# A change to a kernel

A Trainium2 kernel in Tile. Each change is traced through the code before it is run; then its result is given, and at the end why.

## The inputs

From the reference program:

~~~python
D_MODEL = 1024
BATCH = 1
SEQ = 512
DEPTH = 1
CTX_LEN = 256
GRID_W = 64
N_MOD = 6
EPS = 1e-6
GLA_HEADS = 4
GLA_DK = 64
GLA_DV = 128
GLA_LR = 16
GLA_TAU = 16.0
GLA_CHUNK = 64
ML_HEADS = 4
ML_DH = 128
ML_CHUNK = 64
CONV_K = 3
N_GROUPS = 4
EXP_PER_GROUP = 8
N_EXPERTS = N_GROUPS * EXP_PER_GROUP
TOP_K = 2
D_EXPERT = 512
MOE_BLOCK = 128
GLA_QK_W = GLA_HEADS * GLA_DK
GLA_V_W = GLA_HEADS * GLA_DV
ML_W = ML_HEADS * ML_DH
MIX_W = GLA_V_W + ML_W
IN_SPLITS = (GLA_QK_W, GLA_QK_W, GLA_V_W, GLA_V_W, 2 * GLA_LR, 2 * ML_W, ML_W, ML_W, 2 * ML_HEADS, 2 * ML_HEADS)
IN_W = sum(IN_SPLITS)
DEPTH_2 = 2
BRANCH_W = D_MODEL // 2
N_BRANCH = 3
NSA_HEADS = 8
NSA_GROUPS = 2
NSA_HPG = NSA_HEADS // NSA_GROUPS
NSA_DH = BRANCH_W // NSA_HEADS
NSA_KV = NSA_GROUPS * NSA_DH
CMP_BLOCK = 32
CMP_STRIDE = 16
CMP_HIDDEN = 2 * NSA_DH
SEL_BLOCK = 64
SEL_TOPK = 8
WINDOW = 512
Q_BLOCK = 128
RET_HEADS = 4
RET_DV = BRANCH_W // RET_HEADS
RET_DK = RET_DV // 2
RET_CHUNK = 128
def setup_inputs(seed=0):
    out = dict(first_inputs(seed))
    for name, value in second_inputs(seed + 1).items():
        if name != "x":
            out[name + "_2"] = value
    return out
def setup_inputs(seed=0):
    import zlib
    import numpy as np
    out = dict(_drawn_inputs(seed))
    spreads = {}
    factors = {'ml_conv_b': 4.129,
     'ml_i_b': 64.0,
     'router_group_b': 3.158,
     'router_expert_b': 2.828,
     'cmp_pe_k_2': 4.204,
     'ret_gn_2': 2.921,
     'conv_b_2': 3.265,
     'conv_ln_b_2': 6.395}
    for name, (base, spread) in spreads.items():
        noise = np.random.default_rng([zlib.crc32(name.encode()), seed]).standard_normal(out[name].shape)
        drawn = base * np.exp(spread * noise) if base else spread * noise
        out[name] = jnp.asarray(drawn.astype(out[name].dtype))
    for name, factor in factors.items():
        out[name] = (out[name] * factor).astype(out[name].dtype)
    return out
~~~

## The kernel

This version passes the check below. Parts that the changes do not touch are left out, as marked.

~~~python
import itertools
import math
from contextlib import ExitStack
import numpy as np
import concourse.bass as bass
import concourse.tile as tile
from concourse import mybir
from concourse.bass import ds
from concourse._compat import with_exitstack
from concourse.masks import make_identity
F32 = mybir.dt.float32
F32R = mybir.dt.float32r
I32 = mybir.dt.int32
AF = mybir.ActivationFunctionType
OP = mybir.AluOpType
PSUM = bass.MemoryType.PSUM
DRAM = bass.MemoryType.DRAM
EPS = 1e-6
T = 512
TC = 256
TA = T + TC
NEG = -1e30
WF = ["gq0", "gq1", "misc", "gk0", "gk1"] + [f"m{a}{t}" for t in range(4) for a in "kq"]
# ... lines 24 to 33 stand in the diff
def bc(ap, pos, n):
    a = [list(x) for x in ap.ap]
    a.insert(pos, [0, n])
    return bass.AP(tensor=ap.tensor, offset=ap.offset, ap=a)
def make_env(ctx, tc):
    k = K()
    k.tc, k.nc = tc, tc.nc
    nc = k.nc
    k.ctx = ctx
    k.cst = ctx.enter_context(tc.tile_pool(name="cst", bufs=1))
# ... lines 44 to 46 left out
    k.ident = k.cst.tile([128, 128], F32, name="ident")
    make_identity(nc, k.ident)
    k.ones = k.cst.tile([128, 128], F32, name="ones")
    nc.vector.memset(k.ones, 1.0)
# ... lines 51 to 55 left out
def acc(k, shape, name="acc", tag="acc"):
    return k.ps.tile(shape, F32, name=name, tag=tag, bufs=k.pbufs[tag])
def mix(k, shape, name, tag="mix"):
    return k.ps.tile(shape, F32, name=name, tag=tag, bufs=k.pbufs[tag])
def psum_pool(k, es, name, **bufs):
    k.ps = es.enter_context(k.tc.tile_pool(name=name, bufs=1, space=PSUM))
    k.pbufs = bufs
def wtile(k, shape, name, tag):
    n = k.wn[tag]
    k.wn[tag] += 1
# ... lines 66 to 72 stand in the diff
    hi, lo = wtile(k, shape, "hi_" + name, "whi"), wtile(k, shape, "lo_" + name, "wlo")
    nc.scalar.copy(hi, raw)
    nc.vector.tensor_tensor(lo, raw, hi.bitcast(F32), op=OP.subtract)
    return hi, lo
def mm3(k, out, a_hi, a_lo, b_hi, b_lo, start, stop, skip=False):
    mm = k.nc.tensor.matmul
# ... lines 79 to 85 stand in the diff
def gemm_fm(k, w, streams):
    out = []
    for h, n in streams:
        o = acc(k, [128, n], name="fmo")
        nk = len(h[0])
        for kk in range(nk):
            mm3(k, o, w[0][:, kk, :], w[1][:, kk, :], h[0][kk], h[1][kk], kk == 0, kk == nk - 1)
        out.append(o)
    return out
def rstd_cols(k, out, ss, n, invn):
    nc = k.nc
    nc.vector.tensor_scalar(out, ss, invn, EPS, op0=OP.mult, op1=OP.add)
    done = 0
    while done < n:
# ... lines 100 to 122 stand in the diff
    for name, n in [("ada_b", 48), ("norm1", 8), ("norm2", 8), ("fnorm", 8), ("up_b", 4), ("cw", 72), ("cb", 8),
                    ("nmix", 16), ("nmlp", 16), ("nfin", 8), ("dwb", 8), ("lng", 8), ("lnb", 8), ("dww", 248)]:
        VEC[name] = (off, n)
        off += n
    return off
NVEC = _vec_layout()
CONST = {}
def _const_layout():
    off = 0
    for name, n in [("maskF", 128), ("maskR", 128), ("tri", 128), ("desc8", 8), ("m1", 1), ("part", 1), ("exp3", 96),
                    ("k3", 96), ("sel4", 2), ("scan", TA)]:
# ... lines 134 to 137 left out
def _consts():
    c = np.zeros((128, NCONST), np.float32)
    def put(name, a):
        o, n = CONST[name]
        c[:a.shape[0], o:o + n] = a.reshape(a.shape[0], n)
    s, t = np.mgrid[:128, :128]
    same = (s // 64) == (t // 64)
    put("maskF", (same & (s <= t)).astype(np.float32))
    put("maskR", (same & (s >= t)).astype(np.float32))
    j = np.arange(TA)
    put("scan", np.where(np.arange(128)[:, None] < 64, j % 64 != 0, j % 64 != 63).astype(np.float32))
# ... lines 149 to 157 left out
def _consts2():
    parts = []
    off = 0
    def put(name, a):
        nonlocal off
        f = np.zeros((128, a.shape[1]), np.float32)
# ... lines 164 to 192 left out
    kk, n = w.shape
# ... lines 194 to 197 left out
def _layout(i):
# ... lines 199 to 208 left out
    gq, gk, gv, gg, glr, mqk, mv, mo, mi, mf = [w[:, p[a]:p[a + 1]] for a in range(10)]
# ... lines 210 to 215 left out
    vec = np.zeros((128, NVEC), np.float32)
# ... lines 217 to 239 left out
    up = np.zeros((32, 4, 128), np.float32)
    u = i["gla_up_w"][0].reshape(2, 16, 4, 64)
    up[:16, :, :64] = u[0]
    up[16:, :, 64:] = u[1]
    d["up"] = up
    d["ifb"] = np.ascontiguousarray(np.stack([i["ml_i_b"][0].reshape(8), i["ml_f_b"][0].reshape(8)], 1))
    d["rows"] = np.concatenate([i["gla_norm_g"][0], i["ml_norm_g"][0], i["router_group_b"][0],
# ... lines 247 to 256 left out
    for l in range(2):
        w = i["w_in_2"][l]
        q, kc, vc, ks, vs, kw, vw, gn, qr, kr, vr, gr, ca, cb, mg = [w[:, p[a]:p[a + 1]] for a in range(15)]
        f2.append(_chunks(np.concatenate([kc, vc, ks, kw, q, qr, kr, ca, cb, mg], 1), 128))
        t2.append(_kchunks(np.concatenate([vr, gr], 1)))
        g2.append(np.concatenate([vs, vw, gn], 1).reshape(2, 4, 128, 280).transpose(0, 2, 1, 3))
    d["winf2"], d["wint2"], d["wvsw2"] = np.stack(f2), np.stack(t2), np.ascontiguousarray(np.stack(g2))
    d["rel"] = i["rel_table_2"]
    pe = np.stack([i[f"cmp_pe_{n}_2"].reshape(2, 2, 16, 64).transpose(0, 3, 1, 2) for n in "kv"], 1)
    d["pe2"] = np.concatenate([pe, pe], 2)
    d["cw1"] = np.ascontiguousarray(np.stack([i[f"cmp_w1_{n}_2"].reshape(2, 2, 16, 64, 128).transpose(0, 1, 3, 2, 4)
                                              .reshape(2, 128, 16, 128) for n in "kv"], 1))
# ... lines 269 to 274 left out
                         for l in range(2)])
    return d
def vec(k, name, a=0, n=None):
    o, m = VEC[name]
    n = m if n is None else n
    return k.vec[:, o + a:o + a + n]
# ... lines 281 to 301 stand in the diff
    rs = k.sp.tile([128, 4], F32, name="hrs_" + tag, tag="hrs", bufs=2)
    nc.vector.tensor_reduce(rs, sq, axis=mybir.AxisListType.X, op=OP.add)
    rstd_cols(k, rs, rs, 4, 1.0 / 128)
    for i in range(4):
        g = G[i][:, h * 128:(h + 1) * 128]
        nc.vector.scalar_tensor_tensor(g, o[:, i, :], rs[:, i:i + 1], g, op0=OP.mult, op1=OP.mult)
class GemmQueue:
    def __init__(self):
        self.items, self.done, self.it = [], set(), self._run()
    def add(self, name, load, mm, evac):
        self.items.append((name, load, mm, evac))
    def _run(self):
        w, pos = None, 0
        while pos < len(self.items):
# ... lines 316 to 320 left out
            yield from mm(w)
# ... lines 322 to 332 left out
def weave(q, name, fill, *streams):
    live = [[g, 0.0, c] for g, c in streams]
    f = 0.0
    while live or name not in q.done:
        best = min(live, key=lambda s: s[1] / s[2]) if live else None
        if name not in q.done and (best is None or f / fill <= best[1] / best[2]):
            f += q.step()
            continue
        try:
# ... lines 342 to 358 stand in the diff
    B3 = B.rearrange("p (c s) -> p c s", s=64)
    be = k.sp.tile([128, 12], F32, name=f"be{h}", tag="be", bufs=2)
    nc.vector.tensor_copy(be[0:64], B3[0:64, :, 63])
    nc.vector.tensor_copy(be[64:128], B3[64:128, :, 0])
    k2 = U(k, [128, TA], f"k2{h}")
    q2 = U(k, [128, T], f"q2{h}")
    for d in range(2):
        nc.vector.tensor_copy(k2[64 * d:64 * d + 64], kp[h // 2][hh:hh + 64])
        nc.scalar.copy(q2[64 * d:64 * d + 64], qp[h // 2][hh:hh + 64])
    yield 1.0
    de = U(k, [128, 12, 64], f"de{h}")
    tt(de, bc(be, 2, 64), B3, op=OP.subtract)
# ... lines 371 to 378 stand in the diff
    for a, n in ((0, 4), (4, 2)):
        pt = mix(k, [128, n, 128], f"ket{h}{a}")
        for j in range(n):
            nc.tensor.transpose(pt[:, j, :], de2[:, (a + j) * 128:(a + j + 1) * 128], k.ident)
        nc.scalar.copy(ke[:, a:a + n, :], pt)
    yield 0.7
    kv = []
# ... lines 386 to 392 stand in the diff
        P = slice(64 * d, 64 * d + 64)
        order = list(range(12)) if d == 0 else [3, 2, 1, 0] + list(range(11, 3, -1))
        prev = None
        for s in range(11):
            c = order[s]
            slot = (5 + s if d == 0 else 2 - s) if s < 3 else (s - 3 if d == 0 else 10 - s)
            src = kv[c][P, :]
            if prev is None:
                nc.vector.tensor_copy(S[P, slot, :], src)
            else:
                stt(S[P, slot, :], S[P, prev, :], be[P, c:c + 1], src, op0=OP.mult, op1=OP.add)
            prev = slot
        yield 1.0
# ... lines 406 to 413 stand in the diff
    at = U(k, [128, 4, 128], f"at{h}")
    ar = U(k, [128, 4, 128], f"ar{h}")
    for j in range(2):
# ... lines 417 to 423 stand in the diff
        yield 0.9
    tt(at, at, ar, op=OP.add)
    o = mix(k, [128, 4, 128], f"go{h}")
    for i in range(4):
        mm(o[:, i, :], lhsT=at[:, i, :], rhs=gv[h][:, 2 + i, :], start=True, stop=False)
        for j in range(2):
# ... lines 430 to 436 stand in the diff
    tt = nc.vector.tensor_tensor
    r = K()
    u = r.u = pool.tile([128, 6, 16], F32, name="u_tm")
    r.fl = pool.tile([128, 4, 16], F32, name="fl_tm")
    r.MH = pool.tile([128, T], F32R, name="MH")
    r.c = pool.tile([128, 2, 8, 4], F32, name="cb")
# ... lines 443 to 445 left out
    idn = k.ident
# ... lines 447 to 453 left out
    lf, ir = R1[64:72], R2[64:72]
    Ms = [R2[0:8], R2[32:40]]
    for d in range(2):
        F = U(k, [72, TA], f"F{d}")[64:72]
        ur = U(k, [72, TA], f"ur{d}")[64:72]
        M = Ms[d]
        q = slice(32 * d, 32 * d + 8)
        def v(t, sl):
            return t[:, sl] if d == 0 else t[:, sl][:, ::-1]
        ini = 0.0
        for sl in (slice(0, TC), slice(TC, TA)):
            nc.vector.tensor_tensor_scan(v(F, sl), v(lf, sl), v(lf, sl), ini, op0=OP.add, op1=OP.bypass)
            ini = F[:, TC - 1:TC] if d == 0 else F[:, 0:1]
        tt(ur, ir, F, op=OP.subtract)
        ini = 0.0
        for sl in (slice(0, TC), slice(TC, TA)):
            nc.vector.tensor_tensor_scan(v(M, sl), v(ur, sl), v(ur, sl), ini, op0=OP.max, op1=OP.max)
            ini = M[:, TC - 1:TC] if d == 0 else M[:, 0:1]
# ... lines 472 to 495 left out
        cols = slice(12 * d, 12 * d + 4)
# ... lines 497 to 503 left out
def mlstm_scores(k, h, mk, mq, r):
    nc = k.nc
    mm, tt, stt = nc.tensor.matmul, nc.vector.tensor_tensor, nc.vector.scalar_tensor_tensor
    scale = 128.0 ** -0.5
# ... lines 508 to 513 left out
    for d in range(2):
        row = d * 4 + h
        Mb = acc(k, [128, T], f"Mb{h}{d}")
        p = slice(64 * d, 64 * d + 40)
        mm(Mb, lhsT=r.sel[p, row:row + 1].to_broadcast([40, 128]), rhs=r.MH[p], start=True, stop=True)
        w = k.mp[0].tile([128, 4, 128], F32, name=f"w{h}{d}", tag="w", bufs=4)
        e = k.mp[1].tile([128, T], F32, name=f"qe{h}{d}", tag="qe", bufs=4)
        for i in range(4):
            sl = slice(128 * i, 128 * i + 128)
# ... lines 523 to 528 left out
        stt(e, e, scale, mq[h], op0=OP.mult, op1=OP.mult)
        stt(w, ps, scale, w, op0=OP.mult, op1=OP.mult)
# ... lines 531 to 534 left out
def mlstm_head(k, h, mk, mv, r, G, between):
    nc = k.nc
    mm, tt, stt = nc.tensor.matmul, nc.vector.tensor_tensor, nc.vector.scalar_tensor_tensor
# ... lines 538 to 540 left out
    for i in range(6):
        nc.tensor.transpose(pt[i // 4][:, i % 4, :], mk[h][:, 128 * i:128 * i + 128], k.ident)
    for d in range(2):
        kw = k.mp[0].tile([128, 5, 128], F32, name=f"kw{h}{d}", tag="kw", bufs=3)
        for n, i in enumerate((0, 1, 2, 3, 4) if d == 0 else (0, 1, 5, 4, 3)):
            src, c = pt[i // 4][:, i % 4, :], r.kw[:, d, n, h:h + 1]
            if d == 0:
                nc.scalar.activation(kw[:, n, :], src, AF.Copy, scale=c)
            else:
                nc.vector.tensor_scalar(kw[:, n, :], src, c, None, op0=OP.mult)
        KW.append(kw)
    yield 0.7
    yield from between
    for d in range(2):
        row = d * 4 + h
        st = k.mp[1].tile([128, 4, 129], F32, name=f"st{h}{d}", tag="st", bufs=3)
        for j in range(2):
            p = mix(k, [128, 2, 129], f"kv{h}{d}{j}")
            for a in range(2):
# ... lines 560 to 563 left out
                if n == 0:
                    nc.scalar.copy(st[:, 0, :], p[:, 0, :])
                else:
                    stt(st[:, n, :], st[:, n - 1, :], r.dec[:, d, row, n - 1:n], p[:, a, :], op0=OP.mult, op1=OP.add)
                yield 0.5
        ST.append(st)
    y = U(k, [128, 4, 128], f"my{h}")
    for i in range(4):
# ... lines 572 to 575 left out
               stop=True)
        n = k.sp.tile([128, 2], F32, name=f"mr{h}{i}", tag="mr", bufs=4)
        for d in range(2):
            c = 12 * d + h
            nc.vector.tensor_scalar(n[:, d:d + 1], o[:, d, 128:129], -1.0, r.fl[:, i, c:c + 1], op0=OP.mult, op1=OP.max)
        tt(n, n, o[:, :, 128], op=OP.max)
        nc.vector.reciprocal(n, n)
# ... lines 583 to 589 stand in the diff
    mm, tt, stt = nc.tensor.matmul, nc.vector.tensor_tensor, nc.vector.scalar_tensor_tensor
    k.vec = k.cst.tile([128, NVEC], F32, name="vec")
    k.con = k.cst.tile([128, CONST["scan"][0]], F32, name="con")
    k.moe_es = ExitStack()
    ph = k.moe_es.enter_context(tc.tile_pool(name="ph", bufs=1))
    mod = k.mod = k.cst.tile([128, 48, 2], F32, name="mod")
# ... lines 596 to 599 left out
    ap_ = esu.enter_context(tc.tile_pool(name="pa", bufs=1))
    k.sp = esu.enter_context(tc.tile_pool(name="pas", bufs=2))
    hx = [ph.tile([128, 8, T], F32R, name=f"hx{i}", tag=f"hx{i}") for i in range(2)]
    hc = [hcp.tile([128, 8, TC], F32R, name=f"hc{i}") for i in range(2)]
# ... lines 604 to 608 left out
    rows = D["rows"]
    def row_bcast(pool, a, n, name, tag=None):
        t = pool.tile([128, n], F32, name=name, tag=tag or name)
        nc.sync.dma_start(t, bass.AP(tensor=rows.tensor, offset=rows.offset + a, ap=[[0, 128], [1, n]]))
# ... lines 613 to 615 left out
    ep = es2.enter_context(tc.tile_pool(name="pe", bufs=2))
    ctxt = ep.tile([128, 8, TC], F32, name="ctxt", bufs=1)
    xt = ep.tile([128, 8, T], F32, name="xt", bufs=1)
    q = GemmQueue()
    XC = [(hcv, TC), (hxv, T)]
# ... lines 621 to 624 left out
    def ada(b):
        st = []
        def mmf(c):
            def run(w):
                if c == 0:
                    st.append(acc(k, [4, T], f"ada{b}"))
                for a in range(2):
                    kk = 2 * c + a
                    mm(st[0], lhsT=ch[:, kk, :], rhs=w[0][:, a, :], start=(kk == 0), stop=False, skip_group_check=True)
                    mm(st[0][0:2], lhsT=ch[:, kk, 0:2], rhs=w[1][:, a, :], start=False, stop=(kk == 7),
                       skip_group_check=True)
# ... lines 636 to 654 left out
        for kk in range(8):
# ... lines 656 to 661 left out
        mm(p, lhsT=r, rhs=k.ident[0:2, 0:2], start=True, stop=True)
# ... lines 663 to 668 left out
    def modulation(ts, ahead=4):
        ws, rs = [ada_load(t) for t in ts[:ahead]], []
# ... lines 671 to 679 left out
    def fm(name, streams, evac):
        src = D["winf"][WF.index(name)]
        ps = []
        def run(w):
            for h, n in streams:
# ... lines 685 to 689 left out
                ps.append(o)
        q.add(name, lambda: load_w(k, src, name, [128, 8, 128]), run, lambda: evac(*ps))
    def tm(name, hs, evac):
        n = len(hs)
        banks = []
        def run(kh):
            def f(w):
                if kh == 0:
                    banks.extend(acc(k, [128, 2, 256], name="tmo") for _ in range((n + 1) // 2))
                for j, (h, i) in enumerate(hs):
                    sl = slice(i * 128, (i + 1) * 128)
                    for kk in range(4):
                        kf = kh * 4 + kk
                        mm3(k, banks[j // 2][:, j % 2, :], h[0][kf][:, sl], h[1][kf][:, sl], w[0][:, kk, :],
# ... lines 704 to 710 left out
        for kh in range(2):
            src = D["wint"][WT.index(name), kh]
            q.add(f"{name}.{kh}", lambda src=src: load_w(k, src, name, [128, 4, 256]), run(kh), fin if kh else None)
    st = K()
    st.kp, st.qp, st.mk, st.mq = [], [], {}, {}
    def gq_evac(px):
        t = U(k, [128, T], f"qp{len(st.qp)}", long=True)
        nc.scalar.mul(t, px, 0.125)
        st.qp.append(t)
    def misc_evac(pc, px):
        R1 = st.R1 = ap_.tile([128, TA], F32, name="R1")
        R2 = st.R2 = ap_.tile([128, TA], F32, name="R2")
        GL = st.GL = ap_.tile([96, TA], F32R, name="GL")
        fr = U(k, [72, TA], "fr")[64:72]
        for o, sl in ((pc, slice(0, TC)), (px, slice(TC, TA))):
            nc.scalar.copy(GL[0:32, sl], o[0:32, :])
            tt(GL[32:64, sl], o[0:32, :], GL[0:32, sl].bitcast(F32), op=OP.subtract)
# ... lines 728 to 734 stand in the diff
        nc.scalar.copy(t[:, TC:TA], px)
        st.kp.append(t)
    def gv_evac(j):
        def f(n, o):
            if n == 0:
                for a in range(2):
                    st.gv.append(U(k, [128, 6, 128], f"gv{2 * j + a}", long=True))
            for a in range(2):
                nc.scalar.copy(st.gv[2 * j + a][:, n, :], o[:, a * 128:(a + 1) * 128])
        return f
    def mv_evac(j):
        def f(n, o):
            if n == 0:
                for a in range(2):
                    t = U(k, [128, 6, 129], f"mv{2 * j + a}", long=True)
                    nc.gpsimd.memset(t[:, :, 128:129], 1.0)
                    st.mv.append(t)
            for a in range(2):
                nc.scalar.copy(st.mv[2 * j + a][:, n, 0:128], o[:, a * 128:(a + 1) * 128])
        return f
    def gate_evac(nm, j, fn, off):
        def f(i, o):
            if i == 0 and j == 0:
                setattr(st, nm, [U(k, [128, 512], f"G{nm}{a}", long=True) for a in range(4)])
                st.gain = row_bcast(ap_, off, 512, f"gain{nm}", "gain")
            g = getattr(st, nm)[i]
            sl = slice(j * 256, (j + 1) * 256)
            nc.scalar.activation(g[:, sl], o, fn)
            nc.gpsimd.tensor_tensor(g[:, sl], g[:, sl], st.gain[:, sl], op=OP.mult)
        return f
    def conv_evac(t):
        def f(*o):
            dst = U(k, [128, TA if t < 4 else T], f"m{t}", long=True)
            (st.mk if t < 4 else st.mq)[t % 4] = dst
            cw = vec(k, "cw", t * 9, 9)
            bias = vec(k, "cb", t, 1)
            nc.scalar.copy(st.cbx[:, 1:9, 1:65], o[-1].rearrange("p (r c) -> p r c", c=64))
            ac = U(k, [128, 8, 64], f"cacc{t}")
            for n in range(9):
                dy, dx = divmod(n, 3)
                src = st.cbx[:, dy:dy + 8, dx:dx + 64]
# ... lines 776 to 791 left out
    st.gv, st.mv = [], []
# ... lines 793 to 826 left out
    for _ in range(3):
# ... lines 828 to 832 left out
        for _ in range(n):
            next(ms, None)
    def norm_rows(src, n, tag, eng):
        ss = ep.tile([128, n], F32, name=f"ss_{tag}", bufs=1)
        nc.scalar.activation(ss, src[:, 0, :], AF.Square)
        for kk in range(1, 8):
            sq = ep.tile([128, T], F32, name=f"sq_{tag}{kk}", tag="sq", bufs=3)[:, :n]
# ... lines 840 to 842 left out
        nt = n // 128
        ps = mix(k, [128, 8], f"ssp_{tag}")
        for i in range(nt):
            mm(ps[:, i:i + 1], lhsT=ss[:, i * 128:(i + 1) * 128], rhs=k.ones[:, 0:1], start=True, stop=True)
        rs = ep.tile([128, 8], F32, name=f"rs_{tag}", bufs=1)
        rstd_cols(k, rs[:, :nt], ps[:, :nt], nt, 1.0 / 1024)
        step(2)
        rb = mix(k, [128, n], f"rb_{tag}")
        for i in range(nt):
            mm(rb[:, i * 128:(i + 1) * 128], lhsT=rs[:, i:i + 1].to_broadcast([128, 128]), rhs=k.ident, start=True,
               stop=True)
        return rb
    st.ifb = ap_.tile([72, 2], F32, name="ifb")
    nc.sync.dma_start(st.ifb[64:72], D["ifb"])
    upr = ep.tile([96, 4, 128], F32, name="upr", bufs=1)
    up = ap_.tile([96, 4, 128], F32R, name="up")
    for i in range(3):
        nc.sync.dma_start(upr[32 * i:32 * i + 32], D["up"])
    nc.scalar.copy(up, upr)
    tt(up[64:96], upr[64:96], up[64:96].bitcast(F32), op=OP.subtract)
    def modulate(src, hv, s, rb, kk):
        t, A, B = src[:, kk, :], A1[:, kk, s:s + 1], mod[:, kk, s:s + 1]
        tt(t, t, rb, op=OP.mult)
        nc.scalar.activation(hv[0][kk], t, AF.Identity, scale=A, bias=B)
        if kk % 2:
            nc.scalar.activation(t, t, AF.Identity, scale=A, bias=B)
        else:
            nc.vector.tensor_scalar(t, t, A, B, op0=OP.mult, op1=OP.add)
        tt(hv[1][kk], t, hv[0][kk].bitcast(F32), op=OP.subtract)
    k.relg = rel_scratch(k, D)
    rbx = norm_rows(xt, T, "x", nc.vector)
    for kk in range(4):
        modulate(xt, hxv, 0, rbx, kk)
    rbc = norm_rows(ctxt, TC, "c", nc.gpsimd)
    step(99)
    q.step()
    for kk in range(4, 8):
        modulate(xt, hxv, 0, rbx, kk)
    for kk in range(8):
        modulate(ctxt, hcv, 1, rbc, kk)
    nc.sync.dma_start(k.con, D["consts"][:, 0:CONST["scan"][0]])
    es2.close()
    k.up = esu.enter_context(tc.tile_pool(name="pau", bufs=2))
# ... lines 886 to 907 stand in the diff
            return st.mo
        r.AQ = {}
        yield from mlstm_scores(k, 0, st.mk, st.mq, r)
        for h in range(4):
            nxt = mlstm_scores(k, h + 1, st.mk, st.mq, r) if h < 3 else ()
            yield from mlstm_head(k, h, st.mk, st.mv, r, lambda: gates(h), nxt)
    streams = {"g": (gla(), 45.0), "m": (mlstm(), 62.0)}
    for x in PLAN:
        if x[0] == "u":
            q.until(x[1])
        elif x[0] == "r":
            r = mlstm_rows(k, st.R1, st.R2, ap_)
        elif x[0] == "w":
            weave(q, x[1], x[2], streams[x[3]])
        elif x[0] == "p":
            es3.close()
            esg.close()
            k.mp = [es.enter_context(tc.tile_pool(name=f"pam{n}", bufs=1, side=n))
                    for n, es in (("left", esu), ("right", esr))]
    k.late = modulation(list(range(40, 48)))
    mh = [ph.tile([128, 8, T], F32R, name=f"mixT{i}", tag=f"hx{i}") for i in range(2)]
    for kk in range(8):
        src = st.gg if kk < 4 else st.mo
        p = mix(k, [128, T], f"mt{kk}")
        for i in range(4):
            nc.tensor.transpose(p[:, i * 128:(i + 1) * 128], src[i][:, (kk % 4) * 128:(kk % 4 + 1) * 128], k.ident)
        split(k, mh[0][:, kk, :], mh[1][:, kk, :], p)
# ... lines 935 to 940 left out
def first_max(k, sp, out, v, desc, name):
    nc = k.nc
    n = v.shape[2]
# ... lines 944 to 946 left out
    nc.vector.tensor_tensor(out, v, bc(m, 2, n), op=OP.is_equal)
    nc.vector.tensor_tensor(out, out, bc(desc, 1, 4), op=OP.mult)
    nc.vector.tensor_reduce(sm, out, axis=AX, op=OP.max)
    nc.vector.tensor_tensor(out, out, bc(sm, 2, n), op=OP.is_equal)
# ... lines 951 to 965 left out
        src = L[:, :, 4 + 8 * g:12 + 8 * g]
# ... lines 967 to 1001 left out
    st = sp.tile([128, 32], F32, name="starts")
    nc.vector.tensor_tensor_scan(st, cnt, cnt, 0.0, op0=OP.add, op1=OP.bypass)
    tt(st, st, cnt, op=OP.subtract)
    sr = sp.tile([128, 4, 32], F32, name="sr")
    tt(sr, pr, bc(st, 1, 4), op=OP.add)
# ... lines 1007 to 1036 left out
class Expert:
    def __init__(self, k, src_in, src_out, s, hs, Y, n):
        self.k, self.src_in, self.src_out, self.s, self.hs, self.Y, self.n = k, src_in, src_out, s, hs, Y, n
        self.pre = []
    def rows(self):
        k, nc = self.k, self.k.nc
        hi, lo = [k.wk.tile([128, 8, 128], F32R, name=f"xs_{a}", tag=f"xs_{a}", bufs=2) for a in "hl"]
        rows = self.hs[:, :, ds(self.s, 128)]
        nc.scalar.copy(hi, rows)
        nc.vector.tensor_tensor(lo, rows, hi.bitcast(F32), op=OP.subtract)
# ... lines 1047 to 1067 left out
    def gemm(self, o, lh, ll, k0, k1, kn, src, name):
        mm = self.k.nc.tensor.matmul
        for kk in range(k0, k1):
            wh, wl = self.chunk(src(kk), f"{name}{kk}")
            for j in range(2):
                sl = slice(512 * j, 512 * j + 512)
# ... lines 1074 to 1077 left out
    def up(self, k0, k1):
# ... lines 1079 to 1110 left out
def moe(k, D, ph, mh):
    tc, nc, mod = k.tc, k.nc, k.mod
    mm, tt, stt = nc.tensor.matmul, nc.vector.tensor_tensor, nc.vector.scalar_tensor_tensor
    es, esp = k.moe_es, ExitStack()
# ... lines 1115 to 1117 left out
    hsp = es1.enter_context(tc.tile_pool(name="mo_hs", bufs=1, side="right"))
    hs = hsp.tile([128, 8, 1152], F32, name="hs")
# ... lines 1120 to 1122 left out
    sp = es.enter_context(tc.tile_pool(name="mo_small", bufs=1))
    es2 = ExitStack()
    ep = es2.enter_context(tc.tile_pool(name="mo_early", bufs=2))
# ... lines 1126 to 1133 left out
    for kk in range(8):
        mm(p, lhsT=mod[:, 24 + kk, 0:1].to_broadcast([128, 128]), rhs=rw[:, kk, :], start=(kk == 0), stop=(kk == 7))
# ... lines 1136 to 1143 left out
    for f in range(8):
# ... lines 1145 to 1149 left out
        nc.scalar.activation(xa, x, AF.Copy, scale=A2[:, f:f + 1])
        if f == 0:
            nc.scalar.activation(ssa, x, AF.Square)
        else:
            sq = ep.tile([128, T], F32, name=f"sqm{f}", tag="sq", bufs=1)
            nc.scalar.activation(sq, x, AF.Square)
            nc.gpsimd.tensor_tensor(ssa, ssa, sq, op=OP.add)
        mm(pl, lhsT=rw[:, f, :], rhs=xa, start=(f == 0), stop=(f == 7))
# ... lines 1158 to 1183 left out
    for _ in k.late:
# ... lines 1185 to 1215 left out
    def gather():
        for c in range(2):
            rows = []
# ... lines 1219 to 1223 left out
                r = wx.tile([128, T], F32, name=f"row{nm}{c}", tag="row" + nm)
# ... lines 1225 to 1239 left out
    PT = es.enter_context(tc.tile_pool(name="mo_pt", bufs=1)).tile([128, 8, T], F32R, name="PT")
    es3 = ExitStack()
    k.wk = es3.enter_context(tc.tile_pool(name="mo_wk", bufs=2))
# ... lines 1243 to 1259 left out
    todo = [0, 1, None] + list(range(2, 32))
# ... lines 1261 to 1298 left out
    k.hp = k.ctx.enter_context(tc.tile_pool(name="hp", bufs=1, side="right"))
    es4 = ExitStack()
    cp = es4.enter_context(tc.tile_pool(name="mo_cmb", bufs=2, side="right"))
    hv = hpair(k, "h_0")
    norm = FirstNorm(k, cp, vec(k, "fnorm"), vec(k, "nmix", 0, 8), hv[0], hv[1], "x0")
    for q in range(2):
        yh, yl = [], []
        for j in range(8):
# ... lines 1307 to 1310 left out
            hi, lo = [cp.tile([128, 512], F32R, name=f"y{a}{j}{q}", tag="yt", bufs=20) for a in "hl"]
# ... lines 1312 to 1332 left out
def rel_scratch(k, D):
    nc, tc = k.nc, k.tc
    g = k.dram.tile([8, 1024], F32, name="relg")
    with tc.tile_pool(name="rel", bufs=1) as p:
# ... lines 1337 to 1348 left out
class Norm:
    def __init__(self, k, pool, g, hi, lo, tag):
        self.k, self.g, self.hi, self.lo, self.tag, self.pool = k, g, hi, lo, tag, pool
        self.acc = k.hp.tile([128, T], F32, name=f"ssa_{tag}", tag="ssa", bufs=1)
    def prep(self, f):
# ... lines 1354 to 1357 left out
        else:
            sq = self.pool.tile([128, T], F32, name=f"sq_{self.tag}{f}", tag="t", bufs=2)
# ... lines 1360 to 1362 left out
        nc.scalar.activation(self.hi[f], x, AF.Copy, scale=g)
        nc.vector.scalar_tensor_tensor(self.lo[f], x, g, self.hi[f].bitcast(F32), op0=OP.mult, op1=OP.subtract)
    def cols(self):
# ... lines 1366 to 1372 left out
    def rows(self, square=False):
# ... lines 1374 to 1378 left out
        self.rb = k.hp.tile([128, T], F32, name=f"rbs_{self.tag}", tag="rb", bufs=1)
# ... lines 1380 to 1383 left out
class Layer:
# ... lines 1385 to 1388 left out
    def fm(self, name, src, h, evac, nk=8, halves=1):
# ... lines 1390 to 1392 left out
        def mm(w):
            hv = h()
            for j in range(halves):
                o = acc(k, [128, T], name="fmo")
                for kk in range(nk):
                    mm3(k, o, w[0][:, kk, 128 * j:128 * j + 128], w[1][:, kk, 128 * j:128 * j + 128], hv[0][kk],
                        hv[1][kk], kk == 0, kk == nk - 1)
                    if kk % 4 == 3:
                        yield 2.6
                if j < halves - 1:
                    evac(j, o)
                else:
                    ps.append(o)
        self.q.add(name, lambda: load_w(k, src, name, [128, nk, 128 * halves]), mm,
                   lambda: evac(halves - 1, ps.pop()))
    def tm(self, name, j, evac):
        k, D = self.k, self.D
        banks = []
        def mm(kh):
            def run(w):
                if kh == 0:
                    banks.extend(acc(k, [128, 2, 256], name="tmo") for _ in range(2))
                hv = self.hv
                for i in range(4):
                    sl = slice(i * 128, (i + 1) * 128)
                    for kk in range(4):
                        kf = kh * 4 + kk
                        mm3(k, banks[i // 2][:, i % 2, :], hv[0][kf][:, sl], hv[1][kf][:, sl], w[0][:, kk, :],
                            w[1][:, kk, :], kf == 0 and i % 2 == 0, kf == 7, True)
                    if i % 2:
                        yield 2.6
            return run
# ... lines 1425 to 1431 left out
    def queue(self):
        k, D, l, P = self.k, self.D, self.l, self.P
        nc = k.nc
        tt, stt = nc.vector.tensor_tensor, nc.vector.scalar_tensor_tensor
# ... lines 1436 to 1461 left out
                g = P["gp"].tile([128, T], F32, name=f"g{n}{f}", tag="g", bufs=P["gbufs"])
# ... lines 1463 to 1495 left out
    def first(self, name, o):
# ... lines 1497 to 1512 left out
        nc.vector.tensor_tensor(t, P.pop(name), self.norm.rb, op=OP.mult)
        for g in range(2):
            hi, lo = P["K", n, g]
# ... lines 1516 to 1521 left out
    def open_kv(self):
# ... lines 1523 to 1525 left out
        lp = P["lp"] = self.es1.enter_context(tc.tile_pool(name=f"lay_{l}", bufs=1))
# ... lines 1527 to 1534 left out
        kv = P["kv"] = self.es2.enter_context(tc.tile_pool(name=f"kv_{l}", bufs=1))
# ... lines 1536 to 1545 left out
    def vsw(self):
        k, D, l, P = self.k, self.D, self.l, self.P
        nc = k.nc
        def load():
            raw, hi, lo = P["vw"]
# ... lines 1551 to 1555 left out
        def mm(w):
            hv = self.hv
            for i in range(4):
                o = acc(k, [128, 280], name="vsw")
                sl = slice(i * 128, (i + 1) * 128)
                for kk in range(8):
                    mm3(k, o, hv[0][kk][:, sl], hv[1][kk][:, sl], w[0][kk // 4][:, kk % 4, :],
                        w[1][kk // 4][:, kk % 4, :], kk == 0, kk == 7)
                rc = self.norm.rc[:, i:i + 1]
                V = P["V"][:, i]
                ov = o[:, 0:256].rearrange("p (a b c) -> p a b c", a=2, b=2)
                nc.scalar.activation(V[:, :, :, 0:64], ov, AF.Copy, scale=rc)
                for a in range(2):
                    nc.vector.scalar_tensor_tensor(V[:, a, :, 64:128], ov[:, a], rc, V[:, a, :, 0:64].bitcast(F32),
                                                   op0=OP.mult, op1=OP.subtract)
                nc.scalar.activation(P["gn"][:, i, :], o[:, 256:280], AF.Sigmoid, scale=rc)
                yield 2.8
# ... lines 1573 to 1578 left out
        nc.vector.tensor_tensor(z, ps, self.norm.rb, op=OP.mult)
# ... lines 1580 to 1591 left out
    def compress(self):
        k, P, D, l = self.k, self.P, self.D, self.l
        nc = k.nc
        mm, tt = nc.tensor.matmul, nc.vector.tensor_tensor
# ... lines 1596 to 1599 left out
        for n in range(2):
# ... lines 1601 to 1606 left out
            hs = pool.tile([128, 62], F32, name=f"hs{n}")
# ... lines 1608 to 1617 left out
        mm(p, lhsT=w2[0], rhs=P["hT", 0], start=True, stop=True)
        for g in range(2):
            hi, lo = P["K", "sel", g]
# ... lines 1621 to 1633 left out
        z = P["at"].tile([128, T], F32, name=f"zq{j}", tag="z", bufs=1)
        nc.vector.scalar_tensor_tensor(z, o, 0.125, self.norm.rb, op0=OP.mult, op1=OP.mult)
# ... lines 1636 to 1640 left out
    def nsa(self):
        k, P, l = self.k, self.P, self.l
        nc = k.nc
        mm, tt, stt = nc.tensor.matmul, nc.vector.tensor_tensor, nc.vector.scalar_tensor_tensor
        at = P["at"]
        relg = self.relg
        U = {}
# ... lines 1648 to 1651 left out
        def scores(h, p):
# ... lines 1653 to 1663 left out
            big = [at.tile([128, 512], F32, name=f"P{h}{p}{a}", tag="S", bufs=6) for a in range(2 if p == 0 else 4)]
            S = {}
            for e in range(2):
# ... lines 1667 to 1672 left out
                def dot(n, a, b):
                    o = mix(k, [128, b - a], f"s{h}{i}{n}", "s")
                    hi, lo = P["K", n, g]
# ... lines 1676 to 1698 left out
        def values(h, p):
            g = h // 4
            S, den = U.pop((h, p))
# ... lines 1702 to 1714 left out
            def weigh(todo, first, last):
                for n, (ty, e0, b, hi, lo) in enumerate(todo):
# ... lines 1717 to 1719 left out
                    mm(o[0:64, c:256], lhsT=V[:, 0:64], rhs=lo, start=False, stop=(last and n == len(todo) - 1),
                       skip_group_check=True)
            todo = None
            for n, bank in enumerate(banks):
# ... lines 1724 to 1732 left out
                if n == 0:
                    hi, lo = [at.tile([31, 256], F32R, name=f"pc{a}{h}{p}", tag="PTc", bufs=2) for a in "hl"]
                else:
                    hi, lo = [at.tile([128, w], F32R, name=f"pt{a}{h}{p}{n}", tag="PT", bufs=6) for a in "hl"]
# ... lines 1737 to 1742 left out
                todo = []
# ... lines 1744 to 1761 left out
        z = P["gp"].tile([128, T], F32, name=f"rq{j}", tag="w2", bufs=4)
        nc.vector.tensor_tensor(z, o, self.norm.rb, op=OP.mult)
        p2 = mix(k, [128, T], f"rsw{j}", "s")
        nc.tensor.matmul(p2, lhsT=P["swap"], rhs=z, start=True, stop=True)
        t = P["gp"].tile([128, T], F32, name=f"rt{j}", tag="t", bufs=2)
# ... lines 1767 to 1770 left out
    def retention(self):
        k, P, D, l = self.k, self.P, self.D, self.l
        nc = k.nc
        mm, tt = nc.tensor.matmul, nc.vector.tensor_tensor
        gp = P["gp"]
# ... lines 1776 to 1816 left out
        for c in range(4):
# ... lines 1818 to 1821 left out
            lo = gp.tile([128, T], F32R, name=f"rel{c}", tag="w2", bufs=4)
# ... lines 1823 to 1827 left out
    def conv(self):
        k, P, l = self.k, self.P, self.l
        nc = k.nc
        mm, tt, stt = nc.tensor.matmul, nc.vector.tensor_tensor, nc.vector.scalar_tensor_tensor
        lp, gp = P["lp"], P["gp"]
# ... lines 1833 to 1852 left out
        mm(pm, lhsT=k.ones, rhs=s, start=True, stop=True)
# ... lines 1854 to 1879 left out
        for c in range(4):
# ... lines 1881 to 1888 left out
            lo = lp.tile([128, T], F32R, name=f"cvl{c}", tag="cv", bufs=9)
# ... lines 1890 to 1900 left out
        t = self.fp.tile([128, T], F32, name=f"fr{c}", tag="fr")
# ... lines 1902 to 1911 left out
        k.nc.vector.tensor_tensor(t, o, self.norm2.rb, op=OP.mult)
# ... lines 1913 to 1919 left out
    def emit(self):
# ... lines 1921 to 1925 left out
        es = ExitStack()
        P["at"] = es.enter_context(tc.tile_pool(name=f"at_{l}", bufs=1))
# ... lines 1928 to 1930 left out
        es = ExitStack()
        gp = P["gp"] = es.enter_context(tc.tile_pool(name=f"gp_{l}", bufs=1))
# ... lines 1933 to 1937 left out
        rows = D["rows"]
# ... lines 1939 to 1948 left out
        tiles = []
        for f in range(8):
            if f < 4:
                tiles.append([gp.tile([128, T], F32R, name=f"mT{a}{f}", tag="ns", bufs=8) for a in "hl"])
            else:
                tiles.append([P["lp"].tile([128, T], F32R, name=f"mTh{f}", tag="w", bufs=4),
                              gp.tile([128, T], F32R, name=f"mTl{f}", tag="w2", bufs=4)])
# ... lines 1956 to 1962 left out
        es = ExitStack()
# ... lines 1964 to 1970 left out
class LastNorm(Norm):
    def prep(self, f):
# ... lines 1973 to 1976 left out
        else:
            sq = self.pool.tile([128, T], F32, name=f"sq_{self.tag}{f}", tag="t", bufs=2)
# ... lines 1979 to 1992 left out
        self.rb = mix(k, [128, T], "rb_fin", "s")
# ... lines 1994 to 2036 left out
def second_block(k, D, out, norm, hv, close_prev, relg):
    nc = k.nc
    es = ExitStack()
# ... lines 2040 to 2057 left out
    with k.tc.tile_pool(name="fin", bufs=8) as p:
# ... lines 2059 to 2068 left out
def kernel(**inputs):
# ... lines 2070 to 2073 left out
    for name, a in _layout(inputs).items():
        a = np.ascontiguousarray(a)
        arrays[f"in_{name}_dram"] = a
        D[name] = nc.dram_tensor(f"in_{name}_dram", a.shape, mybir.dt.from_np(a.dtype), kind="ExternalInput").ap()
# ... lines 2078 to 2082 left out
~~~

## The check

Each version is built for the chip and then run in the instruction-level simulator with its race detector on. The run must end, and the outputs must be finite and agree with the reference within bounds. A version can fail by a data race, a semaphore race, a deadlock, NaN or inf, wrong values, a read of memory that it has not written, or a refusal by the build. The simulator fills memory that was never written with NaN and refuses most reads of bytes that still belong to an earlier tile. Tile gives a tile its slot at its first write; tiles of one tag take their slots in the order in which the code first writes them, while other ready work may be reordered; a deadlock over slots is found when the kernel is built.

## Change 1, to the kernel above

~~~diff
--- before.py
+++ after.py
@@ -24,10 +24,10 @@
 WT = ["gv0", "gv1", "gg0", "gg1", "mv0", "mv1", "mo0", "mo1"]
 WF2 = (["kc", "vc", "ksel", "kwin"] + [f"{n}{j}" for n in ("q", "qr", "ca", "cb") for j in range(4)] +
        [f"g{n}{f}" for n in range(3) for f in range(8)])
-ORDER = ("msc0 gk0 gv0 gq0 gv1 gq1 gg0 gg1 mq1 gk1 mk0 mq0 mv0 mk2 mk1 mq3 mk3 mq2 mv1 mo0 mo1 "
-         "ada4 ada5 ada6 ada7 ada8 ada9").split()
-PLAN = [("u", "gv1.0"), ("r",), ("w", "mv1.1", 94.0, "g"), ("p",), ("w", "ada93", 44.1, "m")]
-QORDER = "q0 q1 gr0 vr0 ca0 vr1 gr1 q2 cb0 ca1 q3 ca3 ca2 cb1 cb2 cb3 qr0 qr1 qr2 qr3".split()
+ORDER = ("gk0 msc0 gq0 gv0 gv1 gg0 gg1 mq3 gk1 mk0 gq1 mq0 mv0 mq1 mk2 mk1 mk3 mq2 mv1 mo0 mo1 "
+         "ada4 ada5 ada6 ada8 ada9 ada7").split()
+PLAN = [("u", "gv1.0"), ("r",), ("w", "mv1.1", 93.45, "g"), ("p",), ("w", "ada73", 44.25, "m")]
+QORDER = "q0 gr0 q1 vr0 ca0 vr1 gr1 q2 cb0 ca1 q3 ca3 ca2 cb1 cb2 cb3 qr0 qr1 qr2 qr3".split()
 TP = [62.44, 82.18, 45.88, 70.54, 14]
 class K:
     pass
@@ -66,7 +66,7 @@
     if k.wx is not None and n % 3 == 2:
         return k.wx.tile(shape, F32R, name=name, tag=tag, bufs=1)
     return k.wp.tile(shape, F32R, name=name, tag=tag, bufs=2)
-def load_w(k, src, name, shape, cols=None):
+def load_w(k, src, name, shape):
     nc = k.nc
     raw = k.wp.tile(shape, F32, name="raw_" + name, tag="raw", bufs=4)
     nc.sync.dma_start(raw, src)
@@ -79,7 +79,7 @@
     mm(out, lhsT=a_hi, rhs=b_hi, start=start, stop=False, skip_group_check=skip)
     mm(out, lhsT=a_hi, rhs=b_lo, start=False, stop=False, skip_group_check=skip)
     mm(out, lhsT=a_lo, rhs=b_hi, start=False, stop=stop, skip_group_check=skip)
-def split(k, hi, lo, src, eng_hi=None):
+def split(k, hi, lo, src):
     nc = k.nc
     nc.scalar.copy(hi, src)
     nc.vector.tensor_tensor(lo, src, hi.bitcast(F32), op=OP.subtract)
@@ -100,23 +100,6 @@
         m = min(16, n - done)
         nc.gpsimd.tensor_tensor(out[:, done:done + m], out[:, done:done + m], k.mhalf[:, :m], op=OP.pow)
         done += m
-def fm_rstd_bc(k, pool, x_tiles, ntok, tag):
-    nc = k.nc
-    nt = ntok // 128
-    ss = mix(k, [128, 8], name="ss_" + tag)
-    for kk in range(8):
-        sq = pool.tile([128, ntok], F32, name="sq_" + tag, tag="sq")
-        nc.scalar.activation(sq, x_tiles[kk], AF.Square)
-        for i in range(nt):
-            nc.tensor.matmul(ss[:, i:i + 1], lhsT=sq[:, i * 128:(i + 1) * 128], rhs=k.ones[:, 0:1],
-                             start=(kk == 0 and i == 0), stop=(kk == 7), skip_group_check=True)
-    rs = pool.tile([128, 8], F32, name="rs_" + tag, tag="rs", bufs=2)
-    rstd_cols(k, rs[:, :nt], ss[:, :nt], nt, 1.0 / 1024)
-    rb = mix(k, [128, ntok], name="rb_" + tag)
-    for i in range(nt):
-        nc.tensor.matmul(rb[:, i * 128:(i + 1) * 128], lhsT=rs[:, i:i + 1].to_broadcast([128, 128]), rhs=k.ident,
-                         start=True, stop=True)
-    return rb
 VEC = {}
 def _vec_layout():
     off = 0
@@ -281,21 +264,25 @@
 def con(k, name):
     o, n = CONST[name]
     return k.con[:, o:o + n]
-def log_sigmoid(k, out, x_list, bias, tag):
+def log_sigmoid(k, todo, tag):
     nc = k.nc
-    e = U(k, list(out.shape), "lse_" + tag)
-    for x, sl in x_list:
-        nc.scalar.activation(e[:, sl], x, AF.Abs, bias=bias)
-        nc.vector.tensor_scalar(out[:, sl], x, bias, 0.0, op0=OP.add, op1=OP.min)
-    nc.scalar.activation(e, e, AF.Exp, scale=-1.0)
-    nc.scalar.activation(e, e, AF.Ln, bias=1.0)
-    nc.vector.tensor_tensor(out, out, e, op=OP.subtract)
+    es = [U(k, list(out.shape), f"lse_{tag}{n}") for n, (out, _, _) in enumerate(todo)]
+    for e, (out, x_list, bias) in zip(es, todo):
+        for x, sl in x_list:
+            nc.scalar.activation(e[:, sl], x, AF.Abs, bias=bias)
+            nc.vector.tensor_scalar(out[:, sl], x, bias, 0.0, op0=OP.add, op1=OP.min)
+    for e in es:
+        nc.scalar.activation(e, e, AF.Exp, scale=-1.0)
+    for e in es:
+        nc.scalar.activation(e, e, AF.Ln, bias=1.0)
+    for e, (out, _, _) in zip(es, todo):
+        nc.vector.tensor_tensor(out, out, e, op=OP.subtract)
 def U(k, shape, name, dt=F32, long=False):
     n = int(np.prod(shape[1:]))
     assert n <= 774, n
     tag = ("l" if long else "t") + ("2" if n <= 512 else "3")
     return k.up.tile(shape, dt, name=name, tag=tag, bufs=k.ubufs[tag])
-def head_out(k, o, ss_src, G, h, tag):
+def head_out(k, o, G, h, tag):
     nc = k.nc
     sq = U(k, [128, 4, 128], "hsq_" + tag)
     nc.scalar.activation(sq, o, AF.Square)
@@ -342,17 +329,21 @@
             best[1] += next(best[0])
         except StopIteration:
             live.remove(best)
-def gla_head(k, h, kp, qp, gv, GL, up, G, scan, gvm, qm, S):
+def gla_gates(k, hs, GL, up, pool):
+    mm, todo = k.nc.tensor.matmul, []
+    for h in hs:
+        lc = mix(k, [128, TC], f"lgc{h}")
+        lx = mix(k, [128, T], f"lgx{h}")
+        mm(lc, lhsT=up[:, h, :], rhs=GL[:, 0:TC], start=True, stop=True)
+        mm(lx, lhsT=up[:, h, :], rhs=GL[:, TC:TA], start=True, stop=True)
+        todo.append((pool.tile([128, TA], F32, name=f"la{h}", tag="la", bufs=2), [(lc, slice(0, TC)), (lx, slice(TC, TA))],
+                     vec(k, "up_b", h, 1)))
+    log_sigmoid(k, todo, f"a{hs[0]}")
+    return [x[0] for x in todo]
+def gla_head(k, h, la, kp, qp, gv, G, scan, S):
     nc = k.nc
     mm, tt, stt = nc.tensor.matmul, nc.vector.tensor_tensor, nc.vector.scalar_tensor_tensor
     hh = 64 * (h % 2)
-    lc = mix(k, [128, TC], f"lgc{h}")
-    lx = mix(k, [128, T], f"lgx{h}")
-    mm(lc, lhsT=up[:, h, :], rhs=GL[:, 0:TC], start=True, stop=True)
-    mm(lx, lhsT=up[:, h, :], rhs=GL[:, TC:TA], start=True, stop=True)
-    la = U(k, [128, TA], f"la{h}")
-    log_sigmoid(k, la, [(lc, slice(0, TC)), (lx, slice(TC, TA))], vec(k, "up_b", h, 1), f"a{h}")
-    yield 0.4
     B = U(k, [128, TA], f"B{h}")
     nc.vector.tensor_tensor_scan(B[0:64], scan[0:64], la[0:64], 0.0, op0=OP.mult, op1=OP.add)
     nc.vector.tensor_tensor_scan(B[64:128, ::-1], scan[64:128, ::-1], la[64:128, ::-1], 0.0, op0=OP.mult, op1=OP.add)
@@ -371,8 +362,6 @@
     nc.scalar.activation(de, de, AF.Exp, scale=1.0 / 16)
     tt(de, de, k2.rearrange("p (c s) -> p c s", s=64), op=OP.mult)
     nc.scalar.activation(be, be, AF.Exp, scale=1.0 / 16)
-    for j in range(2):
-        nc.scalar.copy(gvm[64 * j:64 * j + 64, :, 128 * j:128 * j + 128], gv[h][64 * j:64 * j + 64])
     yield 1.0
     ke = U(k, [128, 6, 128], f"ke{h}")
     de2 = de.rearrange("p c s -> p (c s)")
@@ -386,7 +375,9 @@
     for j in range(3):
         p = mix(k, [128, 4, 128], f"kv{h}{j}")
         for i in range(2):
-            mm(p[:, 2 * i:2 * i + 2, :], lhsT=ke[:, 2 * j + i, :], rhs=gvm[:, 2 * j + i, :], start=True, stop=True)
+            for a in (slice(0, 64), slice(64, 128)):
+                mm(p[:, 2 * i + a.start // 64, :], lhsT=ke[a, 2 * j + i, :], rhs=gv[h][a, 2 * j + i, :], start=True,
+                   stop=True)
         kv += [p[:, c, :] for c in range(4)]
         yield 0.9
     for d in range(2):
@@ -406,8 +397,6 @@
     e = U(k, [128, T], f"eq{h}")
     nc.scalar.activation(e, B[:, TC:TA], AF.Exp, scale=1.0 / 16)
     tt(q2, q2, e, op=OP.mult)
-    for d in range(2):
-        nc.scalar.copy(qm[64 * d:64 * d + 64, :, d, :], q2[64 * d:64 * d + 64].rearrange("p (a b) -> p a b", b=128))
     nc.scalar.activation(e, B[:, TC:TA], AF.Exp, scale=-1.0 / 16)
     tt(e, e, k2[:, TC:TA], op=OP.mult)
     yield 1.0
@@ -417,7 +406,9 @@
         pa = mix(k, [128, 2, 2, 128], f"pa{h}{j}")
         for i in range(2):
             c = 2 * j + i
-            mm(pa[:, i], lhsT=e[:, c * 128:(c + 1) * 128], rhs=qm[:, c], start=True, stop=True)
+            for d in range(2):
+                a, b = slice(64 * d, 64 * d + 64), slice(c * 128, (c + 1) * 128)
+                mm(pa[:, i, d], lhsT=e[a, b], rhs=q2[a, b], start=True, stop=True)
         sl = slice(2 * j, 2 * j + 2)
         stt(at[:, sl], pa[:, :, 0], 3e38, bc(con(k, "maskF"), 1, 2), op0=OP.min, op1=OP.mult)
         stt(ar[:, sl], pa[:, :, 1], 3e38, bc(con(k, "maskR"), 1, 2), op0=OP.min, op1=OP.mult)
@@ -430,7 +421,7 @@
             c = 2 * i + j
             mm(o[64 * j:64 * j + 64, i, :], lhsT=q2[:, c * 64:(c + 1) * 64], rhs=S[:, c, :], start=False, stop=True)
         yield 0.9
-    head_out(k, o, None, G(), h, f"g{h}")
+    head_out(k, o, G(), h, f"g{h}")
     yield 0.5
 def mlstm_rows(k, R1, R2, pool):
     nc = k.nc
@@ -583,7 +574,7 @@
         nc.scalar.activation(y[:, i, :], o[:, 0, 0:128], AF.Copy, scale=n[:, 0:1])
         stt(y[:, i, :], o[:, 1, 0:128], n[:, 1:2], y[:, i, :], op0=OP.mult, op1=OP.add)
         yield 1.7
-    head_out(k, y, None, G(), h, f"m{h}")
+    head_out(k, y, G(), h, f"m{h}")
     yield 0.5
 def phase_a(k, D):
     tc, nc = k.tc, k.nc
@@ -728,7 +719,7 @@
             nc.scalar.copy(GL[64:96, sl], o[0:32, :])
             nc.vector.tensor_scalar(R2[64:72, sl], o[32:40, :], st.ifb[64:72, 0:1], None, op0=OP.add)
             nc.vector.tensor_copy(fr[:, sl], o[64:72, :])
-        log_sigmoid(k, R1[64:72], [(fr, slice(0, TA))], st.ifb[64:72, 1:2], "f")
+        log_sigmoid(k, [(R1[64:72], [(fr, slice(0, TA))], st.ifb[64:72, 1:2])], "f")
     def gk_evac(pc, px):
         t = U(k, [128, TA], f"kp{len(st.kp)}", long=True)
         nc.scalar.copy(t[:, 0:TC], pc)
@@ -886,22 +877,23 @@
     k.ubufs = {"l2": 12, "t2": 6, "l3": 10, "t3": 4}
     esg = ExitStack()
     gp = esg.enter_context(tc.tile_pool(name="pag", bufs=1))
-    gvm = gp.tile([128, 6, 256], F32, name="gvm")
-    qm = gp.tile([128, 4, 2, 128], F32, name="qm")
     scan = gp.tile([128, TA], F32, name="scan")
     o, m = CONST["scan"]
     nc.sync.dma_start(scan, D["consts"][:, o:o + m])
     S = gp.tile([128, 8, 128], F32, name="S")
     st.cbx = ap_.tile([128, 10, 66], F32, name="cbx")
     st.cbc = ap_.tile([128, 258], F32, name="cbc")
-    for t in (gvm, qm, st.cbx, st.cbc):
+    for t in (st.cbx, st.cbc):
         nc.gpsimd.memset(t, 0.0)
     def gla():
         def gates():
             q.until("gg1.1")
             return st.gg
-        for h in range(4):
-            yield from gla_head(k, h, st.kp, st.qp, st.gv, st.GL, up, gates, scan, gvm, qm, S)
+        for h in range(0, 4, 2):
+            la = gla_gates(k, (h, h + 1), st.GL, up, gp)
+            yield 0.8
+            for j in range(2):
+                yield from gla_head(k, h + j, la[j], st.kp, st.qp, st.gv, gates, scan, S)
     def mlstm():
         def gates(h):
             q.until(f"mo{h // 2}.1")
~~~

### Trace

1. The hunks, in order.
- `ORDER`, `PLAN`, `QORDER`: the GEMM queue is reordered, `gq1` moves behind `gk1 mk0`, and `ada7` becomes the last item, waited for as `ada73`.
- `load_w`, `split`: unused keyword arguments are dropped.
- `fm_rstd_bc`: removed.
- `log_sigmoid`: takes a list and allocates one `U` tile per entry (tag `t3` for width 768).
- `head_out`: `ss_src` is dropped, and both callers follow.
- `gla_gates`: new. It takes four `mix` PSUM tiles for two heads and `la` tiles in pool `gp` (tag `la`, `bufs=2`).
- `gvm` copies removed. The `kv` matmul becomes two K=64 matmuls into PSUM tile `p`.
- `qm` copies removed. The `pa` matmul becomes two K=64 matmuls into PSUM tile `pa`.
- `misc_evac`: calls the list form.
- `gvm`, `qm` and their memsets are removed, and `gla()` walks heads in pairs.

2. The `kv` matmuls, values. `p` is `[128, 4, 128]` fp32, which is 512 × 4 = 2048 bytes per partition, exactly one bank. For j=0, i=0, a=0:64: `lhsT=ke[0:64, 0, :]`, `rhs=gv[h][0:64, 0, :]`, output `p[:, 0, :]`. For a=64:128: `ke[64:128, 0, :]`, `gv[h][64:128, 0, :]`, output `p[:, 1, :]`. For i=1 the outputs are slots 2 and 3 with block 1. The last trip, j=2, i=1, reads block 5 of 6 and writes slots 2 and 3. The old `gvm` held partitions 0:64 in columns 0:128, partitions 64:128 in columns 128:256, and zeros elsewhere, so the sums are the same. Every matmul has `start=True, stop=True` on disjoint columns. The later `start` clears bits and leaves data, and nothing accumulates afterwards, so the values hold.

3. The `kv` matmuls, PE placement. Do the two matmuls of one `i` run on the same row tile? The Trainium skill, "TensorE: Matmul & The Clock Gate", states that the tile's row position comes from the operands' start partition, and that matmuls in distinct row groups run concurrently, starting a few nanoseconds apart. The first has K=64 at partition 0 (rows 0–63). The second has K=64 at partition 64 (rows 64–127). These are two row tiles of the same 64-row mode. Both have M=128, so each writes partitions 0–127, all four quadrants. The columns are 0–127 and 128–255 of one bank.

4. Is a same-bank write from two row tiles allowed? The Trainium skill, "PSUM — Partial Sum Buffer", states that different row tiles may not access one bank at the same time, that software has to synchronise them, and that such a pair in one bank × quadrant raised the collision error at four or more fp32 columns per matmul. Each matmul here writes 128 columns. In-order start and completion of matmuls does not keep their writes from overlapping in time.

5. What orders the pair? The lines are `for a in (slice(0, 64), slice(64, 128)): mm(p[:, 2 * i + a.start // 64, :], ...)`, with no other instruction between them. Tile gives two TensorE instructions queue order only, and that is not enough across row tiles. Both outputs are slices of the single tile `p = mix(k, [128, 4, 128], f"kv{h}{j}")`, so the rule that two live tiles never share a bank does not separate them. The output slices are disjoint and neither reads the other's result, and as two TensorE instructions they get no wait from Tile in any case. The sequence in the bank is rows 0, 64, 0, 64: three unordered adjacent pairs per tile, three tiles per head, four heads. The old single K=128 matmul used the full array and had no such pair. This is a PSUM bank conflict, first met at h=0, j=0.

6. The `pa` matmuls. `pa` is `[128, 2, 2, 128]` fp32, again 2048 bytes and one bank. For j=0, i=0, c=0: d=0 takes `e[0:64, 0:128]` and `q2[0:64, 0:128]` into `pa[:, 0, 0]`, and d=1 takes `e[64:128, 0:128]` and `q2[64:128, 0:128]` into `pa[:, 0, 1]`. The last trip, c=3, reads columns 384:512 of the 512. The arithmetic equals the zero-padded `qm` form. `q2` is written by `tt(q2, q2, e, op=OP.mult)` and `e` by `tt(e, e, k2[:, TC:TA], op=OP.mult)` before the reads. The placement repeats step 5: row tiles at 0 and 64 write one bank back to back, a second instance of the conflict.

7. `gla_gates` slots. It writes `lgc0`, `lgx0`, `lgc1`, `lgx1` under tag `mix`, one bank each. The readers of head 0's tiles are the `Abs` activation and the `tensor_scalar`, which write `lse_a00` and `la0`. Neither needs a further `mix` slot, so with fewer than four slots `lgc1` waits for those readers and then proceeds. The `mix` count is in left-out lines. `la` has two slots for two heads. `la2` needs `la0` released, and its last printed readers are the two scans of head 0, emitted earlier. No cycle forms there.

8. Tag `t3` has four slots. In `log_sigmoid` two `lse` tiles are live, and both are released after the final subtracts. In `gla_head` the wide tiles are `B`, `k2`, `de` and `ke` (768 elements each), four in all, since `la` left the tag. `B0` and `k20` take the free slots and `de0`, `ke0` reuse the `lse` slots. Pressure is lower than before, so this closes. In `gp`, `gvm` (6144 bytes) and `qm` (4096) go, and `la` (2 × 3072) comes: 4096 bytes less.

9. Queue order against Python lookups. `q.until("gv1.0")` covers `gk0 msc0 gq0 gv0`, which supplies `st.GL`, `st.R1`, `kp[0]`, `qp[0]` and `gv[0..1]`. Head 0 forces the queue through `gg1.1`. Head 2 needs `kp[1]` and `qp[1]`, so `mq3 gk1 mk0 gq1` have to be emitted by then. `weave` steps the queue while `f / 93.45 <= best[1] / 45.0`. At head 2 the stream is at about two thirds of its 45.0, so f reaches about 63. The step costs of these items are in left-out lines, so the position of `gq1` cannot be computed exactly. `ada73` follows the naming of `ada93` (item `ada9`, part 3), and `ada7` is now last in `ORDER`. The naming code itself is left out. `mq3` before `mk0` is safe for indexing, because `conv_evac` stores into dicts by `t % 4`.

10. Removed pieces. No printed line calls `fm_rstd_bc` or passes `cols` or `eng_hi`; `norm_rows` does the row norm. The removed memsets of `gvm` and `qm` had no readers other than the removed matmuls. The `misc_evac` call passes one entry with `out=R1[64:72]`. Its `U` tile is allocated as before, with shape `list(out.shape)`.

11. Weighing. The values are arithmetically unchanged, slots and space close, and the reorderings show no printed fault. The fault that stands is in steps 3 to 6: pairs of K=64 matmuls at partitions 0 and 64 write the same PSUM bank with nothing between them. The pattern is in the code on every schedule and is met first at `kv00`. The builder could refuse it, but the printed lines do not show such a check. The forecast is a PSUM bank conflict reported as a data race.

Verdict before the run: it fails with a data race (chance of passing: 17 in 100).

### Result

The version failed with a data race.

~~~text
PsumBankConflict: PSUM bank conflict (core 0): PE WRITE(kv00_1194) and the earlier PE WRITE(kv00_1194) both use PSUM bank 5, partitions 0-31, and nothing orders them: the earlier instruction is PE instruction #649 and engine PE is only synchronized with PE instructions through #642. PSUM collision: two Tensor Engine matmuls from different row tiles (stationary operands at SBUF partitions 0 and 64, tiling mode 64x128) write the same PSUM bank quadrant (partitions 0-127 and 0-127) without ordering. The PE array runs different row tiles of one tiling mode concurrently; on trn2 this is NRT error 1004 (PSUM_COLLISION) at 4 or more fp32 columns per matmul and silently wrong sums at 1-2 columns.
Prior Instruction I-1195 :  PE Matmult wait:S[Activation_49]>=123 out=[dt.float32@kv00_1194_set:[[512, 128], [1, 128]]] in=[dt.float32@gv0_886_set:[[768, 64], [1, 128]], dt.float32@ke0_1183_set:[[768, 64], [1, 128]]] start_tensor_calc=True stop_tensor_calc=True tile_size=(64, 128) tile_position=(0, 0) 
Current Instruction I-1196 :  PE Matmult out=[dt.float32@kv00_1194_set+128:[[512, 128], [1, 128]]] in=[dt.float32@gv0_886_set+49152:[[768, 64], [1, 128]], dt.float32@ke0_1183_set+49152:[[768, 64], [1, 128]]] start_tensor_calc=True stop_tensor_calc=True tile_size=(64, 128) tile_position=(64, 0) 
  Fil
~~~

## Trying a fix

Steps 3 to 6 found it: the cut message names kv00_1194, bank 5, tile positions (0, 0) and (64, 0), instructions I-1195 and I-1196. The patch gives each row half its own PSUM tile, in kv and likewise in pa.

~~~diff
--- before.py
+++ after.py
@@ -372,13 +372,13 @@
         nc.scalar.copy(ke[:, a:a + n, :], pt)
     yield 0.7
-    kv = []
-    for j in range(3):
-        p = mix(k, [128, 4, 128], f"kv{h}{j}")
-        for i in range(2):
-            for a in (slice(0, 64), slice(64, 128)):
-                mm(p[:, 2 * i + a.start // 64, :], lhsT=ke[a, 2 * j + i, :], rhs=gv[h][a, 2 * j + i, :], start=True,
-                   stop=True)
-        kv += [p[:, c, :] for c in range(4)]
-        yield 0.9
+    kv = [None] * 12
+    for j, n in ((0, 2), (2, 4)):
+        for d in range(2):
+            a = slice(64 * d, 64 * d + 64)
+            p = mix(k, [128, n, 128], f"kv{h}{j}{d}")
+            for i in range(n):
+                mm(p[:, i, :], lhsT=ke[a, j + i, :], rhs=gv[h][a, j + i, :], start=True, stop=True)
+                kv[2 * (j + i) + d] = p[:, i, :]
+            yield 0.225 * n
     for d in range(2):
         P = slice(64 * d, 64 * d + 64)
@@ -403,14 +403,11 @@
     at = U(k, [128, 4, 128], f"at{h}")
     ar = U(k, [128, 4, 128], f"ar{h}")
-    for j in range(2):
-        pa = mix(k, [128, 2, 2, 128], f"pa{h}{j}")
-        for i in range(2):
-            c = 2 * j + i
-            for d in range(2):
-                a, b = slice(64 * d, 64 * d + 64), slice(c * 128, (c + 1) * 128)
-                mm(pa[:, i, d], lhsT=e[a, b], rhs=q2[a, b], start=True, stop=True)
-        sl = slice(2 * j, 2 * j + 2)
-        stt(at[:, sl], pa[:, :, 0], 3e38, bc(con(k, "maskF"), 1, 2), op0=OP.min, op1=OP.mult)
-        stt(ar[:, sl], pa[:, :, 1], 3e38, bc(con(k, "maskR"), 1, 2), op0=OP.min, op1=OP.mult)
+    for d, (dst, mask) in enumerate(((at, "maskF"), (ar, "maskR"))):
+        pa = mix(k, [128, 4, 128], f"pa{h}{d}")
+        a = slice(64 * d, 64 * d + 64)
+        for c in range(4):
+            b = slice(c * 128, (c + 1) * 128)
+            mm(pa[:, c, :], lhsT=e[a, b], rhs=q2[a, b], start=True, stop=True)
+        stt(dst, pa, 3e38, bc(con(k, mask), 1, 4), op0=OP.min, op1=OP.mult)
         yield 0.9
     tt(at, at, ar, op=OP.add)
~~~

Every bank now receives only one row tile before its readers release it. The kv tiles rise from three to four per head, while the mix count is left out. Chunks 0 to 3 fill the first two tiles and their readers need no later chunk, so those slots can be released before the last tile is written. The pa count stays two and the yield total stays 2.7 and 1.8. A value or queue-order fault hidden by the race remains the smaller risk. Chance of passing: 85 in 100.

The patched version passed the check.

The run confirms the forecast: the check passes and no hidden fault shows; the patched version was not run on a chip. The patch cures the fault, keeping the K=64 matmuls and needing no wait between the two row tiles, since they write different banks. It gives up the alternation of the two row tiles from one matmul to the next, and takes a fourth `kv` tile per head. The `pa` hunk was not tested alone, and the forecast left the `mix` count open.

## Why change 1 failed

The rule comes from the Trainium skill, "PSUM — Partial Sum Buffer": different row tiles may not access one bank at the same time, and software must synchronise them. Before the change, one K=128 matmul against the zero-padded `gvm`, or `qm` for `pa`, had a single tile position, so queue order was enough. A chip would be harmed: status 1004 by that page.

The trace in hindsight. Step 5 decided it, resting on steps 3 and 4. The second instance, found in step 6 in `pa`, was not reached by the failing run; the patched version does not have it, since each `d` has a `pa` tile of its own. Step 7 rested on the left-out `mix` count, and one detail of it is false: with three slots `lgc0`, `lgx0` and `lgc1` fit, so `lgx1` and not `lgc1` would wait for the readers of head 0's tiles. Its conclusion stands. Step 9 rested on left-out step costs and naming code. The run settles step 11's doubt: the build accepted the kernel. The patched version changes only those two blocks, so the reordering, the `ada73` name and the `gla_gates` slots hold in the simulator.

To carry over. When a K=128 matmul is split into K=64 matmuls whose operands start at partitions 0 and 64, check that each row tile writes its own PSUM tile, or that a wait orders their writes to one bank; writes to disjoint columns of the same bank and quadrant, issued back to back on TensorE with no wait between them, can collide.
